# A change to a kernel

A Trainium2 kernel in raw Bass. Each change is traced through the code before it is run; then its result is given, and at the end why.

## The inputs

From the reference program:

~~~python
D_MODEL = 1024
BATCH = 1
SEQ = 256
DEPTH = 2
DEC_BATCH = 8
DEC_SEQ = 1
PAST_LEN = 2048
PAGE_SIZE = 128
N_HEADS = 8
HEAD_K = D_MODEL // N_HEADS
HEAD_V = D_MODEL // N_HEADS
CHUNK = 32
CONV_W = 3
D_FF = 7 * D_MODEL // 2
N_EXPERTS = 8
TOP_K = 2
N_EVEN = (DEPTH + 1) // 2
N_ODD = DEPTH // 2
EPS = 1e-6
kernel_name = "hgrn2_shortconv_moe_hybrid_step"
F32 = jnp.float32
_drawn_inputs = setup_inputs
def setup_inputs(seed: int = 0) -> dict:
    key = jax.random.key(seed)
    ks = jax.random.split(key, 20)
    n = lambda k, s, sc: jax.random.normal(k, s, F32) * sc
    D = D_MODEL
    return {
        "x_prompt": n(ks[0], (BATCH, SEQ, D), 1.0),
        "x_sample": n(ks[1], (DEC_BATCH, DEC_SEQ, D), 1.0),
        "state_hgrn": n(ks[2], (DEC_BATCH, N_EVEN, N_HEADS, HEAD_K, HEAD_V), 0.5),
        "state_conv": n(ks[3], (DEC_BATCH, N_ODD, CONV_W - 1, D), 1.0),
        "norm_mix": 1.0 + n(ks[4], (DEPTH, D), 0.02),
        "norm_ffn": 1.0 + n(ks[5], (DEPTH, D), 0.02),
        "norm_final": 1.0 + n(ks[6], (D,), 0.02),
        "hgrn_w_in": n(ks[7], (N_EVEN, D, 4 * D), D ** -0.5),
        "hgrn_lb": n(ks[8], (DEPTH + 1, D), 0.1),
        "hgrn_g_norm": 1.0 + n(ks[9], (N_EVEN, D), 0.02),
        "hgrn_w_out": n(ks[10], (N_EVEN, D, D), D ** -0.5),
        "conv_w_in": n(ks[11], (N_ODD, D, 3 * D), D ** -0.5),
        "conv_w": n(ks[12], (N_ODD, CONV_W, D), CONV_W ** -0.5),
        "conv_w_out": n(ks[13], (N_ODD, D, D), D ** -0.5),
        "ffn_w1": n(ks[14], (N_EVEN, D, D_FF), D ** -0.5),
        "ffn_w3": n(ks[15], (N_EVEN, D, D_FF), D ** -0.5),
        "ffn_w2": n(ks[16], (N_EVEN, D_FF, D), D_FF ** -0.5),
        "moe_router": n(ks[17], (N_ODD, D, N_EXPERTS), D ** -0.5),
        "moe_w1": n(ks[18], (N_ODD, N_EXPERTS, D, D_FF), D ** -0.5),
        "moe_w3": n(jax.random.fold_in(ks[19], 0), (N_ODD, N_EXPERTS, D, D_FF), D ** -0.5),
        "moe_w2": n(jax.random.fold_in(ks[19], 1), (N_ODD, N_EXPERTS, D_FF, D), D_FF ** -0.5),
    }
def setup_inputs(seed=0):
    import zlib
    import numpy as np
    out = dict(_drawn_inputs(seed))
    spreads = {}
    factors = {}
    for name, (base, spread) in spreads.items():
        noise = np.random.default_rng([zlib.crc32(name.encode()), seed]).standard_normal(out[name].shape)
        drawn = base * np.exp(spread * noise) if base else spread * noise
        out[name] = __import__('jax').numpy.asarray(drawn.astype(out[name].dtype))
    for name, factor in factors.items():
        out[name] = (out[name] * factor).astype(out[name].dtype)
    return out
~~~

## The kernel

This version passes the check below. Parts that the changes do not touch are left out, as marked.

~~~python
from contextlib import ExitStack
import concourse.bass as bass
from concourse import mybir
ALU = mybir.AluOpType
ACT = mybir.ActivationFunctionType
AX = mybir.AxisListType
F32 = mybir.dt.float32
F32R = mybir.dt.float32r
BF16 = mybir.dt.bfloat16
I32 = mybir.dt.int32
P = 128
EPS = 1e-6
RAW = 3
SPLIT = 3
# ... lines 15 to 17 left out
def build(nc, x_prompt, x_sample, state_hgrn, state_conv, norm_mix, norm_ffn, norm_final,
# ... lines 19 to 21 left out
    D = x_prompt.shape[2]
    TP = x_prompt.shape[1]
    B = x_sample.shape[0]
    T = TP + B
    DT = D // P
    BLK = TP // P
    TT = BLK + 1
    CH = 32
    CPB = P // CH
# ... lines 31 to 33 left out
    FB = FF // FW
    E = moe_router.shape[2]
    CW = 4096
    PW = CW // 2
    rows = [P] * BLK + [B]
    C_IN, C_OUT = 0, 8
    C_FFN = C_OUT + 2
    C_CIN = C_FFN + 3 * FB
    C_COUT = C_CIN + 6
    C_MOE = C_COUT + 2
    JOB = 3 * FB
    SLOTS = 3 * P
    IN_ORDER = [2, 0, 4, 3, 1, 5, 6, 7]
    NORMS = ["mix0", "ffn0", "mix1"]
# ... lines 48 to 51 left out
    with ExitStack() as ctx:
        top = [(nc.sbuf_base + 63) // 64 * 64]
        def at(name, shape, dt, offset):
# ... lines 55 to 68 left out
        xT = keep("xT", [P, DT, T])
# ... lines 70 to 74 left out
        ident = keep("ident", [P, P])
        ones = keep("ones", [P, P])
        causal = keep("causal", [P, P])
        before = keep("before", [P, P])
        before_bf = keep("before_bf", [P, P], BF16)
        ones_bf = keep("ones_bf", [P, P], BF16)
        iota = keep("iota", [P, P])
# ... lines 82 to 86 left out
        eps = keep("eps", [P, 1])
# ... lines 88 to 131 left out
        (sq, sr), _ = region(N0, ("sq", [P, DT, T], F32), ("sr", [P, 2, T], F32))
# ... lines 133 to 137 left out
        UE = 2 + TP + 3 * B
        (zc, ue, yc, cg, cgr), o = region(
            R0, ("zc", [P, 2 * DT, T], F32), ("ue", [P, DT, UE], F32),
# ... lines 141 to 146 stand in the diff
        assert o <= xh_at
        (xs, xgh, xgl, xg, hs, hx, hth, htl), o = region(
            R0, ("xs", [P, TT, D], F32), ("xgh", [P, DT, P], F32R), ("xgl", [P, DT, P], F32R),
# ... lines 150 to 152 left out
        (lg, tk, oh1, oh2, sel, sel_bf, wt, iote, base, cnt, flag, idx, pm), o = region(
            o, ("lg", [P, TT, E], F32), ("tk", [P, 14, TT], F32), ("oh1", [P, TT, E], F32),
            ("oh2", [P, TT, E], F32), ("sel", [P, TT, E], F32),
            ("sel_bf", [P, TT, E], BF16), ("wt", [P, TT, E], F32),
            ("iote", [P, E], F32), ("base", [P, E], F32),
            ("cnt", [P, E], F32), ("flag", [P, NS + 8], I32), ("idx", [P, 2, TT], I32), ("pm", [P, TT, P], F32))
# ... lines 159 to 161 left out
        (gffn,), _ = region(W2_AT + 2 * size([P, PW], F32R), ("gffn", [P, D], F32))
# ... lines 163 to 168 left out
        def bufs(q):
            b = q % SPLIT_M
            return (whi[:, b, :], wlo[:, b, :]) if b < SPLIT else (
                whi2[:, b - SPLIT, :], wlo2[:, b - SPLIT, :])
        Q = [ctx.enter_context(nc.psum_tensor(f"Q{i}", [P, 4, 512], F32)) for i in range(2)]
        sems = {}
        def sem(name):
            if name not in sems:
                sems[name] = ctx.enter_context(nc.semaphore(name))
            return sems[name]
        uses = ["x0", "x1", "vec", "in0", "ss_mix0"] + [f"in{c}" for c in range(1, 5)]
# ... lines 180 to 186 stand in the diff
                n, group = n[:-2], int(n[-1])
            place[n] = (group, taken[group])
            taken[group] += 1
# ... lines 190 to 193 left out
        def quad(name):
            return Q[place[name][0]]
# ... lines 196 to 201 left out
        def before_quad(eng, name):
            _, nth = place[name]
            if nth:
                eng.wait_ge(quad_free(name), 2 * nth)
        def let_go(name):
            return quad_free(name)
        raw_loaded = [[sem(f"raw_loaded{i}_{half}") for half in range(2)] for i in range(RAW)]
        hi_done, lo_done, used = sem("hi_done"), sem("lo_done"), sem("pieces_used")
# ... lines 210 to 246 left out
        def _(sp):
# ... lines 248 to 334 left out
            for c in range(2):
                chunk(C_COUT + c, kp(conv_w_out[0])[:, :, FW * c:FW * (c + 1)])
            def expert(w, e, k0, kn):
                tiles = w.shape[2] // P
# ... lines 339 to 345 stand in the diff
                if not isinstance(k, int):
                    rows_in(k, row)
                chunk(n, expert(moe_w1, e, 0, DT)[:, :, 0:FW], 0)
# ... lines 349 to 371 left out
            sp.wait_ge(sem(f"y_rows{BLK}"), 1)
            sp.dma_start(y_sample[:, 0, :], yrows[0:B, BLK, :]).then_inc(sem("stored"), 16)
# ... lines 374 to 376 left out
            sp.wait_ge(sem("prompt_state_out"), 32)
            sp.wait_ge(sem("conv_out"), 48)
        @block.gpsimd
        def _(pool):
            g = nc.gpsimd
            made = sem("pool_made")
            g.memset(ident[:, :], 0.0).then_inc(made, 1)
            g.memset(ones[:, :], 1.0).then_inc(made, 1)
            g.memset(causal[:, :], 1.0).then_inc(made, 1)
            g.memset(before[:, :], 1.0).then_inc(made, 1)
            g.memset(eps[:, :], EPS).then_inc(made, 1)
# ... lines 388 to 390 left out
            g.affine_select(out=ident[:, :], in_=ident[:, :], compare_op=ALU.not_equal, fill=1.0,
                            base=0, pattern=[[-1, P]], channel_multiplier=1).then_inc(made, 1)
            c3 = causal[:, :].rearrange("p (c t) -> p c t", t=CH)
            g.affine_select(out=causal[:, :], in_=causal[:, :], compare_op=ALU.is_ge, fill=0.0,
                            base=0, pattern=[[1, P]], channel_multiplier=-1).then_inc(made, 1)
            g.affine_select(out=before[:, :], in_=before[:, :], compare_op=ALU.is_gt, fill=0.0,
                            base=0, pattern=[[1, P]], channel_multiplier=-1).then_inc(made, 1)
            pool.wait_ge(made, 9)
            g.affine_select(out=c3, in_=c3, compare_op=ALU.is_ge, fill=0.0,
                            base=0, pattern=[[-CH, CPB], [0, CH]], channel_multiplier=1
# ... lines 401 to 463 left out
            spread_values(15)
            pool.wait_ge(sem("xh_out"), 6)
# ... lines 466 to 473 stand in the diff
                        out=xg_rows[:, :],
                        out_offset=bass.IndirectOffsetOnAxis(ap=idx[0:rows[t], choice, t:t + 1], axis=0),
                        in_=xs[0:rows[t], t, :], in_offset=None).then_inc(sem("dispatched"), 16)
# ... lines 477 to 484 left out
        def _(act):
            a = nc.scalar
            emitted = [0]
            def hi(p, slot, half, buf):
                n3 = (p // 2) // RAW + 1 if isinstance(p, int) else None
                if n3 is not None:
                    act.wait_ge(raw_loaded[slot][half], 16 * n3)
                    if p >= SPLIT:
                        act.wait_ge(used, p - SPLIT + 1)
                a.activation(whi[:, buf, :], raw[:, slot, PW * half:PW * (half + 1)],
                             ACT.Copy).then_inc(hi_done, 1)
            def split_to(p):
                while emitted[0] < p:
                    q = emitted[0]
                    hi(q, (q // 2) % RAW, q % 2, q % SPLIT)
                    emitted[0] += 1
            def step(p):
                split_to(p + 1 + AHEAD)
                act.wait_ge(used, p + 1)
            def squares(which, j):
                act.wait_ge(sem("x_ready_" + which), j + 1)
                a.activation(squares_of(which)[0][:, 4 * j:4 * j + 4, :], xT[:, 4 * j:4 * j + 4, :], ACT.Square
                             ).then_inc(sem("squared"), 1)
# ... lines 508 to 513 left out
            def root(which):
                act.wait_ge(sem("squares_summed"), NORMS.index(which) + 1)
                a.activation(rs[:, :], ss_bank(which)[:, 0:T], ACT.Sqrt, bias=eps[:, :],
                             scale=1.0 / D).then_inc(sem("norm_rooted"), 1)
            act.wait_ge(sem("x_turned"), 1)
            a.activation(xT[:, 0:4, :], quad("x0")[:, :, 0:T], ACT.Copy).then_inc(sem("x_ready_mix0"), 1)
            act.wait_ge(sem("x_ready_mix0"), 1)
            act.sem_inc(let_go("x0"), 2)
            split_to(1)
            act.wait_ge(sem("x_turned"), 2)
            a.activation(xT[:, 4:8, :], quad("x1")[:, :, 0:T], ACT.Copy).then_inc(sem("x_ready_mix0"), 1)
            act.wait_ge(sem("x_ready_mix0"), 2)
            act.sem_inc(let_go("x1"), 2)
            act.wait_ge(sem("vec_turned"), 1)
            a.activation(vecs[:, :], quad("vec")[:, 0, 0:NV], ACT.Copy).then_inc(sem("vecs_copied"), 1)
            act.wait_ge(sem("vecs_copied"), 1)
            high_half("mix0", 0)
            a.activation(bufT[:, :, :, :].rearrange("p d b r -> p (d b r)"),
                         quad("vec")[:, 1, 0:2 * B * DT], ACT.Copy).then_inc(sem("vecs_copied"), 1)
# ... lines 533 to 555 left out
                              U[:, NC - 1, :, :]).then_inc(sem("prompt_state_out"), 16)
# ... lines 557 to 569 left out
            def root_o(g, b):
                act.wait_ge(sem("o_summed"), 3 * g + b + 1)
                a.activation(sums_of(oroot, g, b), sums_of(osum, g, b), ACT.Sqrt, bias=eps[:, :],
                             scale=1.0 / P).then_inc(sem("o_rooted"), 1)
# ... lines 574 to 584 left out
            def forget(j):
                act.wait_ge(sem("z_ready"), 2 * j + 1)
                act.wait_ge(sem("lb_ready"), 1)
                for h in range(4 * j, 4 * j + 4):
                    a.activation(z[:, DT + h, :], z[:, DT + h, :], ACT.Identity, bias=lbs[:, 4, h:h + 1],
                                 scale=lbs[:, 5, h:h + 1]).then_inc(sem("f_ready"), 1)
# ... lines 591 to 594 left out
            def keys(j):
                act.wait_ge(sem("f_ready"), 4 * j + 4)
                a.activation(kk[:, 4 * j:4 * j + 4, :], z[:, DT + 4 * j:DT + 4 * j + 4, :], ACT.Identity,
                             bias=ones[:, 0:1], scale=-1.0).then_inc(sem("kk_ready"), 1)
# ... lines 599 to 658 left out
            act.wait_ge(used, 2 * C_OUT + 4)
# ... lines 660 to 667 left out
            def ffn_high(b, w2_used, fh=fh):
                act.wait_ge(sem("fx_ready"), b + 1)
                if w2_used is not None:
                    act.wait_ge(used, w2_used)
                a.activation(fh[:, :, :], fx[:, :, :], ACT.Copy).then_inc(sem("fh_ready"), 1)
            def hi_rel(base, reg):
                n = base // 2
                act.wait_ge(raw_loaded[n % RAW][base % 2], (reg + (n // RAW + 1)) * 16)
                act.wait_ge(used, reg * 6 + (base - SPLIT + 1))
                a.activation(whi[:, base % SPLIT, :],
                             raw[:, n % RAW, PW * (base % 2):PW * (base % 2 + 1)],
                             ACT.Copy).then_inc(hi_done, 1)
# ... lines 680 to 709 left out
            act.dma_start(gffn[:, :], norm_ffn[1:2, :].to_broadcast([P, D])).then_inc(sem("gffn_loaded"), 16)
            split_to(2 * (C_COUT - 1) + 2)
            for j in range(2):
                split_to(2 * C_CIN + 11 + j + AHEAD)
                act.wait_ge(used, 2 * C_CIN + 11 + j)
# ... lines 715 to 725 stand in the diff
            split_to(2 * C_MOE)
            M0 = 2 * C_MOE
            def hi_m(k, q0, q1, reg=None):
                for q in range(q0, q1):
# ... lines 730 to 735 left out
                    act.wait_ge(used, free)
                    a.activation(bufs(q)[0], raw[:, n % RAW, PW * (q % 2):PW * (q % 2 + 1)],
                                 ACT.Copy).then_inc(hi_done, 1)
            def early(q):
                if q < SPLIT:
                    act.wait_ge(used, M0 + q - SPLIT + 1)
                hi_m(0, q, q + 1)
            early(0)
# ... lines 744 to 773 stand in the diff
            act.wait_ge(sem("top_gap"), 1)
            a.activation(tk[:, 4, :], tk[:, 3, :], ACT.Exp).then_inc(sem("top_exp"), 1)
            act.wait_ge(sem("xl_cout"), 2)
            act.dma_start(gfin[:, :], norm_final[None, :].to_broadcast([P, D])).then_inc(sem("gfin_loaded"), 16)
            act.wait_ge(sem("moe_ready"), 1)
            def silu(nth, last):
                act.wait_ge(used, last)
                act.wait_ge(sem("hx_ready"), nth + 1)
                a.activation(hs[:, :], Q[0][:, 0, :], ACT.Silu).then_inc(sem("hs_ready"), 1)
# ... lines 783 to 789 left out
            def body(k, e, row, ahead):
                pk = k * (2 * JOB) + M0
                kb = k * FB
                def high(nth, w2_used):
                    act.wait_ge(sem("h_turned"), nth + 1)
                    act.wait_ge(used, w2_used)
# ... lines 796 to 820 left out
                act.wait_ge(used, last)
# ... lines 822 to 829 left out
            act.sem_inc(sem("all_stored"), 1)
            for t in range(TT):
# ... lines 832 to 836 left out
                a.activation(tk[0:r, 12, t:t + 1], tk[0:r, 12, t:t + 1], ACT.Sqrt, bias=eps[0:r, :],
                             scale=1.0 / D).then_inc(sem("rt_final"), 1)
        @block.vector
        def _(dve):
# ... lines 841 to 843 left out
            def then(ins):
                chained[0] += 1
                ins.then_inc(sem("dve_chain"), 1)
                dve.wait_ge(sem("dve_chain"), chained[0])
            def lo_ins(slot, half, high, low):
                v.tensor_tensor(low, raw[:, slot, PW * half:PW * (half + 1)],
                                high.bitcast(F32), ALU.subtract).then_inc(lo_done, 1)
            def split_to(p):
                while emitted[0] < p:
                    q = emitted[0]
                    dve.wait_ge(hi_done, q + 1)
                    lo_ins((q // 2) % RAW, q % 2, whi[:, q % SPLIT, :], wlo[:, q % SPLIT, :])
                    emitted[0] += 1
            def step(p):
                split_to(p + 1 + AHEAD)
                dve.wait_ge(used, p + 1)
# ... lines 860 to 875 left out
                dve.wait_ge(sem("squared"), 2 * NORMS.index(which) + j + 1)
# ... lines 877 to 880 left out
                                ).then_inc(sem("squares_added"), 1)
# ... lines 882 to 976 left out
                        dve.wait_ge(sem("prompt_state_out"), 16 * g)
# ... lines 978 to 1238 left out
            for c in range(6):
# ... lines 1240 to 1245 left out
                if kind == 0:
                    then(v.tensor_tensor(zcc[:, ds, :], quad(name)[:, :, 0:T], rstd4, ALU.mult))
                    dve.sem_inc(let_go(name), 2)
                    then(v.tensor_tensor(zcc[:, ds, :], zcc[:, ds, :], rstd4, ALU.mult))
                elif kind == 1:
# ... lines 1251 to 1256 left out
                    dve.sem_inc(let_go(name), 2)
# ... lines 1258 to 1272 left out
                    if j == 1:
                        v.tensor_copy(cg[:, :, 0:2], ue[:, :, TP:S0]).then_inc(sem("cg_ready"), 1)
                        v.tensor_copy(cg[:, :, 2:2 + B], ues[:, :, :, 2]).then_inc(sem("cg_ready"), 1)
                else:
                    dve.wait_ge(sem("ycr"), 2 * j + 2)
                    v.tensor_tensor(xn[:, ds, :], zb[:, ds, :], quad(name)[:, :, 0:T], ALU.mult
                                    ).then_inc(sem("by"), 2)
                    dve.wait_ge(sem("by"), 2 * j + 2)
                    dve.sem_inc(let_go(name), 2)
# ... lines 1282 to 1309 stand in the diff
            then(v.tensor_copy(lg[0:B, BLK, :], quad("route")[0:B, 0, BLK * E:TT * E]))
            def bc(t):
# ... lines 1312 to 1317 stand in the diff
                then(v.tensor_reduce(tk[:, 2, :], wt[:, :, :], AX.X, ALU.max))
                then(v.tensor_tensor(oh[:, :, :], wt[:, :, :], bc(tk[:, 2, :]), ALU.is_equal))
                if n == 0:
                    then(v.scalar_tensor_tensor(out=lg[:, :, :], in0=oh[:, :, :], scalar=-3e38,
                                                in1=lg[:, :, :], op0=ALU.mult, op1=ALU.add))
# ... lines 1323 to 1342 stand in the diff
                                ALU.subtract).then_inc(sem("xgl_ready"), 1)
            dve.wait_ge(sem("rank_mm"), 1)
            rk = quad("route")[:, 0, 0:TT * E].rearrange("p (t e) -> p t e", e=E)
            then(v.scalar_tensor_tensor(out=tk[:, 13, :], in0=rk[:, :, 0], scalar=1.0, in1=sel[:, :, 0],
                                        op0=ALU.add, op1=ALU.mult))
# ... lines 1348 to 1369 stand in the diff
            dve.sem_inc(sem("top_gap"), 1)
            for c in (1, 2):
                then(v.tensor_scalar(flag[:, c * E:(c + 1) * E], cnt[:, :], float(P * c), None,
                                     ALU.is_gt))
            then(v.tensor_reduce(tk[:, 2, 0:1], cnt[:, :], AX.X, ALU.max))
            then(v.tensor_scalar(flag[:, NS:NS + 1], tk[:, 2, 0:1], float(P), None, ALU.is_gt))
            dve.sem_inc(sem("hx_ready"), 1)
            dve.sem_inc(sem("y_copied"), 1)
# ... lines 1378 to 1383 stand in the diff
            dve.wait_ge(sem("top_exp"), 1)
            then(v.tensor_scalar(tk[:, 5, :], tk[:, 4, :], 1.0, None, ALU.add))
            then(v.reciprocal(tk[:, 6, :], tk[:, 5, :]))
            then(v.tensor_tensor(tk[:, 7, :], tk[:, 4, :], tk[:, 6, :], ALU.mult))
            M0 = 2 * C_MOE
            def lo_m(k, q0, q1, reg=None):
                for q in range(q0, q1):
                    w = k * (2 * JOB) + (M0 + q + 1)
                    dve.wait_ge(hi_done, w if reg is None else w + reg * 6)
                    lo_ins((q // 2) % RAW, q % 2, *bufs(q))
            def mul(nth, last):
                dve.wait_ge(used, last)
# ... lines 1396 to 1404 left out
            def body(k, e, row, ahead):
                pk = k * (2 * JOB) + M0
                kb = k * FB
                def low(nth):
                    dve.wait_ge(sem("hth_ready"), nth + 1)
                    v.tensor_tensor(htl[:, :, :].rearrange("p a s -> p (a s)"), Q[0][:, 2, :],
                                    hth[:, :, :].rearrange("p a s -> p (a s)").bitcast(F32),
                                    ALU.subtract).then_inc(sem("htl_ready"), 1)
# ... lines 1413 to 1435 left out
            dve.wait_ge(sem("xr_ready"), 2 * TT)
            dve.wait_ge(sem("gfin_loaded"), 16)
            for t in range(TT):
# ... lines 1439 to 1446 left out
                dve.sem_inc(sem("combined"), 1)
# ... lines 1448 to 1455 left out
        def _(pe):
            t_ = nc.tensor
# ... lines 1458 to 1474 left out
            def sum_squares(which):
                before_quad(pe, "ss_" + which)
                pe.wait_ge(sem("squares_added"), 2 * NORMS.index(which) + 2)
# ... lines 1478 to 1481 left out
                mm.then_inc(sem("squares_summed"), 1)
            def three(out, w, lo, wslice, xhi, xlo, start, stop, **kw):
# ... lines 1484 to 1501 stand in the diff
                    for k in range(4):
                        kt = 4 * half + k
                        c = k * FW + j * P
# ... lines 1505 to 1510 stand in the diff
                return quad(f"rec{g}")
            def scores(g):
# ... lines 1513 to 1580 left out
            def read_state(h):
# ... lines 1582 to 1586 left out
                for b in range(B):
                    m, j = b // 4, b % 4
                    mm = t_.matmul(rec(g)[CH * j:CH * j + 2, 3, P * (h % 4):P * (h % 4 + 1)],
                                   qs[:, h, b, 1 - m:3 - m], st_of(h)[:, b, :], start=(m == 0), stop=(m == 1),
                                   skip_group_check=True)
# ... lines 1592 to 1698 left out
            def up(q, base, reg):
                for half in range(2):
# ... lines 1701 to 1704 left out
                    else:
                        pe.wait_ge(lo_done, reg * 6 + (p + 1))
                    norm = "ffn0" if reg is None and q == 0 and half == 1 else None
                    project_half(p % SPLIT, half, (QA, QB)[q], norm).then_inc(used, 1)
            def down(base, b, reg, fh=fh, fl=fl):
                pe.wait_ge(lo_done, base + 2 if reg is None else reg * 6 + (base + 2))
                pe.wait_ge(sem("fl_ready"), b + 1)
                for j in range(2):
# ... lines 1713 to 1721 left out
                    else:
                        mm.then_inc(used, 2)
# ... lines 1724 to 1743 left out
            def last_down(base):
                pe.wait_ge(sem("fl_ready"), FB)
                for half in range(2):
                    pe.wait_ge(lo_done, base + half + 1)
                    for j in range(2):
                        pe.wait_ge(sem("x_added"), 2 * FB - 1 + j)
                        for d in range(4):
                            for k in range(2 * half, 2 * half + 2):
                                c = (k % 2) * D + (4 * j + d) * P
                                mm = three((QA, QB)[j][:, d, 0:T], whi, wlo,
                                           (slice(None), (base + half) % SPLIT, slice(c, c + P)),
                                           fh_last[:, k, :], fl_last[:, k, :], k == 0, k == 3)
                        if j == 0 and half == 1:
# ... lines 1757 to 1787 stand in the diff
                        out = quad("xt")[0:r, t, P * d:P * (d + 1)] if j else \
                            quad("route")[0:r, 1 + t, P * d:P * (d + 1)]
# ... lines 1790 to 1796 stand in the diff
                out = quad("route")[:, 0, E * u:E * (u + 1)]
                for s in range(min(u, TT)):
                    r = rows[s]
                    mm = t_.matmul(out, ones_bf[0:r, :], sel_bf[0:r, s, :], start=(s == 0),
                                   stop=(u == TT and s == TT - 1))
                if u < TT:
# ... lines 1803 to 1826 stand in the diff
                        w = slice(FW * c, FW * (c + 1))
                        out = Q[0][:, bank, :]
                        t_.matmul(out, xgh[:, kt, :], high[:, w], start=(kt == 0), stop=False)
                        t_.matmul(out, xgh[:, kt, :], low[:, w], start=False, stop=False)
                        mm = t_.matmul(out, xgl[:, kt, :], high[:, w], start=False,
                                       stop=(kt == DT - 1))
                    mm.then_inc(used, 1)
            def turn_rows(k):
                pe.wait_ge(sem("xg_loaded"), k * 16)
                for d in range(DT):
                    mm = t_.transpose(Q[1][:, 2 + d // 4, P * (d % 4):P * (d % 4 + 1)],
                                      xg[:, P * d:P * (d + 1)], ident[:, :])
                mm.then_inc(sem("xg_turned"), 1)
# ... lines 1840 to 1849 stand in the diff
            def body(k, e, row, ahead):
                def turn(nth):
                    pe.wait_ge(sem("hx_ready"), nth + 2)
                    for c in range(4):
                        mm = t_.transpose(Q[0][:, 2, P * c:P * (c + 1)], hx[:, P * c:P * (c + 1)],
                                          ident[:, :])
                    mm.then_inc(sem("h_turned"), 1)
                def down_m(nth, q, reg, begin, last):
                    pe.wait_ge(sem("htl_ready"), nth + 1)
                    for half in range(2):
# ... lines 1860 to 1871 left out
                        mm.then_inc(used, 1)
# ... lines 1873 to 1889 left out
                up_m(1, k, q + 2, None)
                if ahead:
                    turn_rows(k + 1)
# ... lines 1893 to 1899 stand in the diff
                    down_m(kb + (FB - 1), q + 10, None, False, True)
                else:
# ... lines 1902 to 1925 left out
~~~

## The check

Each version is built for the chip and then run in the instruction-level simulator with its race detector on. The run must end, and the outputs must be finite and agree with the reference within bounds. A version can fail by a data race, a semaphore race, a deadlock, NaN or inf, wrong values, a read of memory that it has not written, or a refusal by the build. The simulator fills memory that was never written with NaN and refuses most reads of bytes that still belong to an earlier tile.

## Change 1, to the kernel above

~~~diff
--- before.py
+++ after.py
@@ -141,6 +141,7 @@
             ("yc", [P, DT, UE - 2], F32), ("cg", [P, DT, 2 + B], F32), ("cgr", [2 + B, D], F32))
         assert o <= N0
         conv_end = o
+        sqx = sq
         (xr,), o = region(xh_at, ("xr", [P, TT, D], F32))
         assert o <= xh_at + 2 * size([P, DT, T], F32)
         (ybuf, gfin), o = region(xn_at, ("ybuf", [P, D], F32), ("gfin", [P, D], F32))
@@ -180,7 +181,7 @@
         uses += ["rec0@0", "in5@1", "in6@1", "in7@1", "rec1@0", "out00@1", "out01@1",
                  "out10@0", "out11@1", "up0@0", "ss_ffn0@1", "up1@1"]
         uses += ["cin0", "ss_mix1"] + [f"cin{c}" for c in range(1, 6)]
-        uses += ["cg@1", "cout0", "cout1", "route", "xt"]
+        uses += ["cg@0", "cout0@0", "cout1", "route", "xt"]
         place, taken, group = {}, [0, 0], 0
         for n in uses:
             if "@" in n:
@@ -339,7 +340,7 @@
                 return w[0].rearrange("e (k p) n -> p (e k) n", p=P)[:, bass.ds(e * tiles + k0, kn), :]
             def rows_in(k, row):
                 sp.wait_ge(sem("dispatched"), 2 * TT * 16)
-                sp.wait_ge(sem("xg_turned"), k)
+                sp.wait_ge(sem("xg_turned"), k + 1)
                 sp.dma_start(xg[:, :], xg_rows[bass.ds(row, P), :]).then_inc(sem("xg_loaded"), 16)
             def head(k, e, row):
                 n = k * JOB + C_MOE
@@ -466,8 +467,15 @@
             pool.wait_ge(sem("xl_out"), 6)
             g.memset(zeros[:, :], 0.0).then_inc(sem("zeros_made"), 1)
             pool.wait_ge(sem("zero_filled"), 32 * (FB - 1))
+            pool.wait_ge(sem("gffn_loaded"), 16)
+            for t in range(TT):
+                r = rows[t]
+                pool.wait_ge(sem("xr_ready"), t + 1)
+                g.tensor_tensor(xs[0:r, t, 0:512], xr[0:r, t, 0:512], gffn[0:r, 0:512], ALU.mult
+                                ).then_inc(sem("xs_gained"), 1)
             pool.wait_ge(sem("idx_ready"), 1)
             for t in range(TT):
+                pool.wait_ge(sem("xs_low"), t + 1)
                 pool.wait_ge(sem("xs_ready"), t + 1)
                 for choice in range(2):
                     g.indirect_dma_start(
@@ -715,11 +723,12 @@
                 act.wait_ge(sem("by"), 2 * j + 2)
                 a.activation(xh[:, 4 * j:4 * j + 4, :], xn[:, 4 * j:4 * j + 4, :], ACT.Copy
                              ).then_inc(sem("xh_cout"), 1)
-            act.wait_ge(sem("cg_turned"), 1)
-            a.activation(cgr[:, :].rearrange("r (j n) -> r j n", j=2), quad("cg")[0:2 + B, 0:2, :],
-                         ACT.Copy).then_inc(sem("cg_rows"), 1)
-            act.wait_ge(sem("cg_rows"), 1)
-            act.sem_inc(let_go("cg"), 2)
+                if j == 0:
+                    act.wait_ge(sem("cg_turned"), 1)
+                    a.activation(cgr[:, :].rearrange("r (j n) -> r j n", j=2), quad("cg")[0:2 + B, 0:2, :],
+                                 ACT.Copy).then_inc(sem("cg_rows"), 1)
+                    act.wait_ge(sem("cg_rows"), 1)
+                    act.sem_inc(let_go("cg"), 2)
             act.dma_start(conv_prompt[0, 0], cgr[0:2, :]).then_inc(sem("conv_out"), 16)
             act.dma_start(conv_sample[:, 0, 1, :], cgr[2:2 + B, :]).then_inc(sem("conv_out"), 16)
             act.dma_start(conv_sample[:, 0, 0, :], state_conv[:, 0, 1, :]).then_inc(sem("conv_out"), 16)
@@ -744,30 +753,44 @@
             def row_half(t, j):
                 r = rows[t]
                 return (quad("route")[0:r, 1 + t, :] if j == 0 else quad("xt")[0:r, t, :])
-            act.wait_ge(sem("rt_cleared"), 1)
-            for j in range(2):
+            def row_squares(j):
+                act.wait_ge(sem("x_ready_ffn1"), 4 * j + 1)
+                a.activation(sqx[:, 4 * j:4 * j + 4, :], xT[:, 4 * j:4 * j + 4, :], ACT.Square
+                             ).then_inc(sem("squared"), 1)
+            def rows_out(j):
                 act.wait_ge(sem("xt_turned"), j + 1)
                 for t in range(TT):
-                    r = rows[t]
-                    a.activation(xs[0:r, t, 512 * j:512 * (j + 1)], row_half(t, j), ACT.Square,
-                                 accum_out=tk[0:r, 9 + j, t:t + 1]).then_inc(sem("row_squares"), 1)
-                if j == 0:
-                    early(1)
-            act.wait_ge(sem("ss_rows"), 1)
-            a.activation(tk[:, 10, :], tk[:, 9, :], ACT.Sqrt, bias=eps[:, :], scale=1.0 / D
-                         ).then_inc(sem("rt_ffn1"), 1)
-            act.wait_ge(used, 2 * C_COUT + 4)
-            for t in range(TT):
-                for j in range(2):
                     a.activation(xr[0:rows[t], t, 512 * j:512 * (j + 1)], row_half(t, j), ACT.Copy
                                  ).then_inc(sem("xr_ready"), 1)
+            act.wait_ge(sem("rt_cleared"), 1)
+            row_squares(0)
+            early(1)
+            row_squares(1)
+            act.wait_ge(used, 2 * C_COUT + 4)
+            rows_out(0)
+            act.wait_ge(sem("squares_summed"), len(NORMS) + 1)
+            for r, ts in ((P, slice(0, BLK)), (B, slice(BLK, TT))):
+                a.activation(tk[0:r, 10, ts], quad("xt")[0:r, 3, ts], ACT.Sqrt, bias=eps[0:r, :], scale=1.0 / D
+                             ).then_inc(sem("rt_ffn1"), 1)
+            act.wait_ge(sem("rstd_ready"), 1)
+            for t in range(TT):
+                r = rows[t]
+                act.wait_ge(sem("xs_gained"), t + 1)
+                a.activation(xs[0:r, t, 0:512], xs[0:r, t, 0:512], ACT.Copy, scale=tk[0:r, 11, t:t + 1]
+                             ).then_inc(sem("xs_low"), 1)
+            rows_out(1)
             early(2)
+            def gathered_half(half):
+                act.wait_ge(sem("xg_turned"), half + 1)
+                a.activation(xgh[:, 4 * half:4 * half + 4, :].rearrange("p d s -> p (d s)"),
+                             Q[0][:, 2 + half, :], ACT.Copy).then_inc(sem("xgh_ready"), 1)
             def gathered(k):
-                act.wait_ge(sem("xg_turned"), k + 1)
+                act.wait_ge(sem("xg_turned"), k + 2)
                 act.wait_ge(used, k * (2 * JOB) + (M0 - 4))
                 a.activation(xgh[:, :, :].rearrange("p (j d) s -> p j (d s)", j=2), Q[1][:, 2:4, :],
                              ACT.Copy).then_inc(sem("xgh_ready"), 1)
-            gathered(0)
+            gathered_half(0)
+            gathered_half(1)
             act.wait_ge(sem("conv_out"), 48)
             for q in range(SPLIT, AHEAD_M):
                 early(q)
@@ -1282,28 +1305,39 @@
                     if j == 0:
                         step(p + 2)
                     low_cout(j)
-            for c in range(2):
-                if c == 0:
-                    step(2 * C_COUT)
-                    step(2 * C_COUT + 1)
+            step(2 * C_COUT)
+            step(2 * C_COUT + 1)
+            then(v.tensor_tensor(xT[:, 0:4, :], xT[:, 0:4, :], quad("cout0")[:, :, 0:T], ALU.add))
+            dve.sem_inc(let_go("cout0"), 2)
+            dve.sem_inc(sem("x_ready_ffn1"), 1)
+            dve.wait_ge(hi_done, 2 * C_MOE + 1)
+            lo_ins(0, 0, *bufs(0))
+            dve.wait_ge(sem("conv_out"), 48)
+            dve.wait_ge(sem("prompt_state_out"), 32)
+            v.memset(tk[:, 9:11, :], 0.5).then_inc(sem("rt_cleared"), 1)
+            then(v.memset(lg[:, :, :], 0.0))
+            then(v.tensor_scalar(iote[:, :], iota[:, 0:E], -1.0, float(E), ALU.mult, ALU.add))
+            then(v.tensor_scalar(base[:, :], iota[:, 0:E], float(SLOTS), None, ALU.mult))
+            then(v.tensor_copy(before_bf[:, :], before[:, :]))
+            then(v.tensor_copy(ones_bf[:, :], ones[:, :]))
+            def add_row_squares(j):
+                dve.wait_ge(sem("squared"), 2 * len(NORMS) + j + 1)
+                n = 4 * j
+                then(v.tensor_tensor(sqx[:, n:n + 2, :], sqx[:, n:n + 2, :], sqx[:, n + 2:n + 4, :], ALU.add))
+                v.tensor_tensor(sqx[:, n, :], sqx[:, n, :], sqx[:, n + 1, :], ALU.add
+                                ).then_inc(sem("squares_added"), 1)
+            add_row_squares(0)
+            split_to(2 * C_MOE)
+            for d in range(4):
+                if d < 3:
+                    dve.wait_ge(sem("cout1_group"), d + 1)
                 else:
-                    split_to(2 * C_MOE)
                     dve.wait_ge(used, 2 * C_COUT + 4)
-                then(v.tensor_tensor(xT[:, 4 * c:4 * c + 4, :], xT[:, 4 * c:4 * c + 4, :],
-                                     quad(f"cout{c}")[:, :, 0:T], ALU.add))
-                dve.sem_inc(let_go(f"cout{c}"), 2)
-                dve.sem_inc(sem("x_ready_ffn1"), 1)
-                if c == 0:
-                    dve.wait_ge(hi_done, 2 * C_MOE + 1)
-                    lo_ins(0, 0, *bufs(0))
-                    dve.wait_ge(sem("conv_out"), 48)
-                    dve.wait_ge(sem("prompt_state_out"), 32)
-                    v.memset(tk[:, 9:11, :], 0.5).then_inc(sem("rt_cleared"), 1)
-                    then(v.memset(lg[:, :, :], 0.0))
-                    then(v.tensor_scalar(iote[:, :], iota[:, 0:E], -1.0, float(E), ALU.mult, ALU.add))
-                    then(v.tensor_scalar(base[:, :], iota[:, 0:E], float(SLOTS), None, ALU.mult))
-                    then(v.tensor_copy(before_bf[:, :], before[:, :]))
-                    then(v.tensor_copy(ones_bf[:, :], ones[:, :]))
+                v.tensor_tensor(xT[:, 4 + d, :], xT[:, 4 + d, :], quad("cout1")[:, d, 0:T], ALU.add
+                                ).then_inc(sem("x_ready_ffn1"), 1)
+            dve.wait_ge(sem("x_ready_ffn1"), 5)
+            dve.sem_inc(let_go("cout1"), 2)
+            add_row_squares(1)
             dve.wait_ge(sem("lg_mm"), 1)
             then(v.tensor_copy(lg[:, 0:BLK, :], quad("route")[:, 0, 0:BLK * E].rearrange(
                 "p (t e) -> p t e", e=E)))
@@ -1312,6 +1346,10 @@
                 return t.unsqueeze(2).to_broadcast([P, TT, E])
             iob = iote[:, :].unsqueeze(1).to_broadcast([P, TT, E])
             for n, oh in ((0, oh1), (1, oh2)):
+                if n == 1:
+                    dve.wait_ge(sem("rt_ffn1"), 2)
+                    then(v.reciprocal(tk[:, 11, :], tk[:, 10, :]))
+                    dve.sem_inc(sem("rstd_ready"), 1)
                 then(v.tensor_reduce(tk[:, n, :], lg[:, :, :], AX.X, ALU.max))
                 then(v.tensor_tensor(wt[:, :, :], lg[:, :, :], bc(tk[:, n, :]), ALU.is_equal))
                 then(v.tensor_tensor(wt[:, :, :], wt[:, :, :], iob, ALU.mult))
@@ -1323,20 +1361,22 @@
             then(v.tensor_tensor(sel[:, :, :], oh1[:, :, :], oh2[:, :, :], ALU.add))
             then(v.tensor_copy(sel_bf[:, :, :], sel[:, :, :]))
             dve.sem_inc(sem("sel_ready"), 1)
-            dve.wait_ge(sem("row_squares"), 2 * TT)
-            then(v.tensor_tensor(tk[:, 9, :], tk[:, 9, :], tk[:, 10, :], ALU.add))
-            dve.sem_inc(sem("ss_rows"), 1)
             def early(q):
                 dve.wait_ge(hi_done, 2 * C_MOE + q + 1)
                 lo_ins((q // 2) % RAW, q % 2, *bufs(q))
             def dispatch(t):
                 r = rows[t]
-                dve.wait_ge(sem("xr_ready"), 2 * t + 2)
-                v.scalar_tensor_tensor(out=xs[0:r, t, :], in0=xr[0:r, t, :],
-                                       scalar=tk[0:r, 11, t:t + 1], in1=gffn[0:r, :],
+                v.scalar_tensor_tensor(out=xs[0:r, t, 512:D], in0=quad("xt")[0:r, t, :],
+                                       scalar=tk[0:r, 11, t:t + 1], in1=gffn[0:r, 512:D],
                                        op0=ALU.mult, op1=ALU.mult).then_inc(sem("xs_ready"), 1)
+            def gathered_half(half):
+                dve.wait_ge(sem("xgh_ready"), half + 1)
+                v.tensor_tensor(xgl[:, 4 * half:4 * half + 4, :].rearrange("p d s -> p (d s)"),
+                                Q[0][:, 2 + half, :],
+                                xgh[:, 4 * half:4 * half + 4, :].rearrange("p d s -> p (d s)").bitcast(F32),
+                                ALU.subtract).then_inc(sem("xgl_ready"), 1)
             def gathered(k):
-                dve.wait_ge(sem("xgh_ready"), k + 1)
+                dve.wait_ge(sem("xgh_ready"), k + 2)
                 v.tensor_tensor(xgl[:, :, :].rearrange("p (j d) s -> p j (d s)", j=2),
                                 Q[1][:, 2:4, :],
                                 xgh[:, :, :].rearrange("p (j d) s -> p j (d s)", j=2).bitcast(F32),
@@ -1348,22 +1388,22 @@
             for t in range(TT):
                 v.tensor_scalar(pm[:, t, :], iota[:, :], 1.0, tk[:, 13, t:t + 1], ALU.add, ALU.is_equal
                                 ).then_inc(sem("pm_ready"), 1)
-            dve.wait_ge(sem("rt_ffn1"), 1)
-            then(v.reciprocal(tk[:, 11, :], tk[:, 10, :]))
+            then(v.tensor_tensor(lg[:, :, :], rk, base[:, :].unsqueeze(1).to_broadcast([P, TT, E]),
+                                 ALU.add))
+            then(v.tensor_copy(cnt[:, :], quad("route")[:, 0, TT * E:(TT + 1) * E]))
+            dve.sem_inc(sem("ranks_read"), 1)
             dve.wait_ge(sem("gffn_loaded"), 16)
+            dve.wait_ge(sem("xt_turned"), 2)
             for t in range(TT):
                 dispatch(t)
-            then(v.tensor_tensor(lg[:, :, :], rk, base[:, :].unsqueeze(1).to_broadcast([P, TT, E]),
-                                 ALU.add))
+            early(1)
+            gathered_half(0)
             for choice, oh in ((0, oh1), (1, oh2)):
                 then(v.tensor_tensor(wt[:, :, :], lg[:, :, :], oh[:, :, :], ALU.mult))
                 then(v.tensor_reduce(tk[:, 7 + choice, :], wt[:, :, :], AX.X, ALU.add))
                 then(v.tensor_copy(idx[:, choice, :], tk[:, 7 + choice, :]))
             dve.sem_inc(sem("idx_ready"), 1)
-            then(v.tensor_copy(cnt[:, :], quad("route")[:, 0, TT * E:(TT + 1) * E]))
-            dve.sem_inc(sem("ranks_read"), 1)
-            early(1)
-            gathered(0)
+            gathered_half(1)
             early(2)
             then(v.tensor_tensor(tk[:, 3, :], tk[:, 1, :], tk[:, 0, :], ALU.subtract))
             then(v.tensor_tensor(tk[:, 3, :], tk[:, 3, :], tk[:, 11, :], ALU.mult))
@@ -1378,6 +1418,7 @@
             dve.sem_inc(sem("y_stored"), 16)
             dve.sem_inc(sem("flags"), 1)
             dve.wait_ge(sem("xs_ready"), TT)
+            dve.wait_ge(sem("xr_ready"), 2 * TT)
             dve.sem_inc(sem("moe_ready"), 1)
             for q in range(3, AHEAD_M):
                 early(q)
@@ -1484,18 +1525,18 @@
                 t_.matmul(out, w[wslice], xhi, start=start, stop=False, **kw)
                 t_.matmul(out, w[wslice], xlo, start=False, stop=False, **kw)
                 return t_.matmul(out, lo[wslice], xhi, start=False, stop=stop, **kw)
-            def project(n, name, ready, norm=None, between=None, per_half=1, at=2):
+            def project(n, name, ready, norm=None, between=None, per_half=1, at=2, groups=None):
                 before_quad(pe, name)
                 for half in range(2):
                     p = 2 * n + half
                     pe.wait_ge(lo_done, p + 1)
                     if ready:
                         pe.wait_ge(sem(ready), (half + 1) * per_half)
-                    mm = project_half(p % SPLIT, half, quad(name), norm if half else None, at)
+                    mm = project_half(p % SPLIT, half, quad(name), norm if half else None, at, groups if half else None)
                     mm.then_inc(used, 1)
                     if half == 0 and between:
                         between()
-            def project_half(buf, half, q, norm=None, at=2):
+            def project_half(buf, half, q, norm=None, at=2, groups=None):
                 for j in range(4):
                     if j == at and norm:
                         sum_squares(norm)
@@ -1505,6 +1546,8 @@
                         mm = three(q[:, j, 0:T], whi, wlo,
                                    (slice(None), buf, slice(c, c + P)), xh[:, kt, :], xl[:, kt, :],
                                    kt == 0, kt == DT - 1)
+                    if groups and j < 3:
+                        mm.then_inc(sem(groups), 1)
                 return mm
             zq, zf, zv = z[:, 0:DT, :], z[:, DT:2 * DT, :], z[:, 2 * DT:3 * DT, :]
             def rec(g):
@@ -1757,31 +1800,43 @@
                             mm.then_inc(sem("w2_half"), 1)
                     mm.then_inc(used, 1)
             last_down(P0 + 4 + 6 * (FB - 1))
+            def turn_cg():
+                pe.wait_ge(sem("cg_ready"), 2)
+                before_quad(pe, "cg")
+                for d in range(DT):
+                    mm = t_.transpose(quad("cg")[0:2 + B, d // 4, P * (d % 4):P * (d % 4 + 1)],
+                                      cg[:, d, :], ident[:, :])
+                mm.then_inc(sem("cg_turned"), 1)
             for c in range(6):
                 if c == 0:
                     project(C_CIN, "cin0", "xl_mix1", "mix1", per_half=4)
                 else:
-                    project(C_CIN + c, f"cin{c}", None)
-            pe.wait_ge(sem("cg_ready"), 2)
-            before_quad(pe, "cg")
-            for d in range(DT):
-                mm = t_.transpose(quad("cg")[0:2 + B, d // 4, P * (d % 4):P * (d % 4 + 1)],
-                                  cg[:, d, :], ident[:, :])
-            mm.then_inc(sem("cg_turned"), 1)
+                    project(C_CIN + c, f"cin{c}", None, between=turn_cg if c == 5 else None)
+            def sum_rows():
+                pe.wait_ge(sem("squares_added"), 2 * len(NORMS) + 2)
+                for j in range(2):
+                    for t in range(TT):
+                        r = rows[t]
+                        mm = t_.matmul(quad("xt")[0:r, 3, t:t + 1], sqx[:, 4 * j, P * t:P * t + r], ones[:, 0:1],
+                                       start=(j == 0 and t == 0), stop=(j == 1), skip_group_check=True)
+                mm.then_inc(sem("squares_summed"), 1)
             def route(j):
                 pe.wait_ge(sem("x_ready_ffn1"), j + 1)
                 before_quad(pe, "xt" if j else "route")
                 if j == 0:
                     pe.wait_ge(sem("router_scaled"), 1)
-                for t in range(TT):
-                    r = rows[t]
-                    for d in range(4 * j, 4 * j + 4):
+                for d in range(4 * j, 4 * j + 4):
+                    if j == 1:
+                        pe.wait_ge(sem("x_ready_ffn1"), d - 2)
+                    for t in range(TT):
+                        r = rows[t]
                         mm = t_.matmul(quad("route")[0:r, 0, E * t:E * (t + 1)],
                                        xT[:, d, P * t:P * t + r], router[:, d, :],
                                        start=(t == 0 and d == 0),
                                        stop=(t == TT - 1 and d == DT - 1), skip_group_check=True)
                 if j == 1:
                     mm.then_inc(sem("lg_mm"), 1)
+                    sum_rows()
                 for t in range(TT):
                     r = rows[t]
                     for d in range(4):
@@ -1790,7 +1845,7 @@
                         mm = t_.transpose(out, xT[:, 4 * j + d, P * t:P * t + r], ident[:, :])
                 mm.then_inc(sem("xt_turned"), 1)
             project(C_COUT, "cout0", "xl_cout")
-            project(C_COUT + 1, "cout1", None, between=lambda: route(0))
+            project(C_COUT + 1, "cout1", None, between=lambda: route(0), groups="cout1_group")
             route(1)
             pe.wait_ge(sem("sel_ready"), 1)
             for u in range(TT + 1):
@@ -1803,24 +1858,26 @@
                     r = rows[u]
                     mm = t_.matmul(out, before_bf[0:r, :], sel_bf[0:r, u, :], start=(u == 0), stop=True)
             mm.then_inc(sem("rank_mm"), 1)
-            pe.wait_ge(sem("pm_ready"), TT)
-            pe.wait_ge(sem("xr_ready"), 2 * TT)
             M0 = 2 * C_MOE
-            for t in range(TT):
-                r = rows[t]
-                pe.wait_ge(sem("xs_ready"), t + 1)
-                for d in range(DT):
-                    mm = t_.matmul(Q[1][:, 2 + d // 4, P * (d % 4):P * (d % 4 + 1)],
-                                   xs[0:r, t, P * d:P * (d + 1)], pm[0:r, t, :],
-                                   start=(t == 0 and d % 4 == 0), stop=(t == TT - 1),
-                                   skip_group_check=True)
-            mm.then_inc(sem("xg_turned"), 1)
+            for half in range(2):
+                for t in range(TT):
+                    r = rows[t]
+                    pe.wait_ge(sem("pm_ready"), t + 1)
+                    pe.wait_ge(sem("xs_ready") if half else sem("xs_low"), t + 1)
+                    for d in range(4 * half, 4 * half + 4):
+                        mm = t_.matmul(Q[0][:, 2 + half, P * (d % 4):P * (d % 4 + 1)],
+                                       xs[0:r, t, P * d:P * (d + 1)], pm[0:r, t, :],
+                                       start=(t == 0 and d % 4 == 0), stop=(t == TT - 1),
+                                       skip_group_check=True)
+                mm.then_inc(sem("xg_turned"), 1)
             def piece(k, q, reg):
                 w = k * (2 * JOB) + (M0 + q + 1)
                 pe.wait_ge(lo_done, w if reg is None else w + reg * 6)
-            def up_m(bank, k, q, reg):
+            def up_m(bank, k, q, reg, first=False):
                 for half in range(2):
                     piece(k, q + half, reg)
+                    if first:
+                        pe.wait_ge(sem("xgl_ready"), half + 1)
                     high, low = bufs(q + half)
                     for c in range(4):
                         kt = 4 * half + c
@@ -1840,10 +1897,10 @@
             def head(k, e, row):
                 if not isinstance(k, int):
                     turn_rows(k)
+                    pe.wait_ge(sem("xgl_ready"), k + 2)
                 else:
                     pe.wait_ge(sem("ranks_read"), 1)
-                pe.wait_ge(sem("xgl_ready"), k + 1)
-                up_m(0, k, 0, None)
+                up_m(0, k, 0, None, isinstance(k, int))
                 if isinstance(k, int):
                     pe.wait_ge(sem("moe_ready"), 1)
                 up_m(1, k, 2, None)
@@ -1893,7 +1950,7 @@
                 down_m(kb + (FB - 2), q + 4, None, False, False)
                 if ahead:
                     pe.wait_ge(sem("hs_ready"), kb + FB)
-                    pe.wait_ge(sem("xgl_ready"), k + 2)
+                    pe.wait_ge(sem("xgl_ready"), k + 3)
                     up_m(0, k, q + 6, None)
                     turn(kb + (FB - 1))
                     up_m(1, k, q + 8, None)
~~~

### Trace

1. Hunks in order.
 - `sqx = sq`: squares buffer at N0, [P,8,264] F32.
 - `uses`: cg moves to quad 0, cout0 is pinned to quad 0.
 - SP `rows_in`: `xg_turned` threshold k+1.
 - Pool: writes the low half of `xs` (`xs_gained`), and dispatch also waits on `xs_low`.
 - ACT: cg copy moves into the j==0 trip; `row_squares`, `rows_out`, root from xt bank 3, scaling of the low half, `gathered_half`.
 - DVE: cout1 added per bank, `add_row_squares`, reciprocal at n==1, `dispatch` of the high half from PSUM, earlier ranks read, `gathered_half`, `moe_ready` after `xr_ready` 6.
 - PE: `groups`, `turn_cg` inside cin5, `sum_rows`, `route` reordered, gather into Q[0] banks 2 and 3, xgl thresholds +1.

2. Can `turn_cg` hang? It runs between the halves of cin5 and calls `before_quad(pe, "cg")` on quad 0. If cin5 held quad 0, PE would wait for a release that follows cin5's second half, for ever. The group-advance lines after `taken[group] += 1` are left out. Plain toggling from `up1@1` gives cin0=0, ss_mix1=1, cin1=0, cin2=1, cin3=0, cin4=1, cin5=0, which would hang. If ss names do not advance the group, cin1=1, cin2=0, cin3=1, cin4=0, cin5=1, and cg waits only on cin4. The list writes `"ss_ffn0@1", "up1@1"`, an ss name sharing the next name's quad, and the second rule also puts rec0 on 0 and in5 on 1 as pinned. The printed lines do not settle it; the second reading fits, but the risk stays.

3. The rest of cg under that reading: cg_ready 2 comes from kind 1 at j==1 (cin3). The cin4 quad is released by DVE after `by` 2, before `step(p + 2)`. ACT at j=0 waits used 2C_CIN+11, which is cin5's first half, issued before `turn_cg`. ACT then waits `cg_turned` and releases. cout0 waits for that release. No cycle.

4. cout1. PE half 1 increments `cout1_group` at j=0,1,2; `used` reaches 2C_COUT+4 at j=3. DVE d=0 waits 1, d=2 waits 3, d=3 waits used. It reads bank d while PE writes bank d+1, different banks. `x_ready_ffn1` goes 1, then 2,3,4,5; DVE waits 5 before `let_go("cout1")`. PE `route(1)` waits 2, then the quad release, then d-2 = 2..5. All are met.

5. Squares. NORMS has 3 names, so `squared` stands at 6; the new waits are 7 and 8. ACT j=0 waits `x_ready_ffn1` 1, j=1 waits 5. `early(1)` between them needs used M0-1, cout1's first half, already issued by PE. `squares_added` becomes 8 and PE waits 8; `squares_summed` becomes 4 and ACT waits 4. DVE folds four slots of each half into slot 4j, with a chain wait between the adds. Does `sqx` hit live data? The conv region ends at or below N0 by `assert o <= N0`. The MoE buffers shown, xs to pm, add to roughly 35.4 KB against the conv region's 39,296 bytes, so they end below N0 too. The addresses of xh and xl relative to N0 are left out.

6. `sum_rows` in xt bank 3: start only at j=0,t=0 clears the bank's bits in four quadrants. t=1 and t=2 then overwrite clear columns, and j=1 accumulates. This matches the Trainium skill's PSUM page on `first_mm`. Row transposes use banks 0 to 2, so ACT's read of bank 3 meets no PE write. For t=2 only 8 rows are written, and ACT reads `[0:B]` there; the rest of `tk` row 10 holds 0.5 from the memset. `route` with t inside d still starts once, at d=0,t=0.

7. Low half of `xs`. ACT `rows_out(0)` waits used 2C_COUT+4, so xh/xl under xr are finished. `xr_ready` 1..3 are the low halves; Pool waits t+1 and multiplies SBUF operands only, as GpSimd must. ACT waits `rstd_ready` and `xs_gained` t+1, scales in place, increments `xs_low`. `rstd_ready` needs DVE past `lg_mm` and `rt_ffn1` 2; both sqrt instructions increment it. Ahead of its `xs_gained` work Pool waits on nothing later than this. The final value is x*gain*rstd, as before.

8. High half: DVE reads `quad("xt")[0:r, t, :]` in `dispatch` after `xt_turned` 2. ACT `rows_out(1)` copies the same bank to xr after the same count. Nothing orders these two reads. The skill's PSUM page says even read against read on one bank × quadrant collides on hardware. No bytes are written by either, so a detector that looks for a write finds nothing; whether this one flags two readers is not shown. A real exposure, not a certain failure here.

9. Gather. PE half 0 writes Q[0] bank 2, formerly route rows t=1, after `xs_low` 1. ACT is strict FIFO and that scale follows all of `rows_out(0)`. Half 1 writes bank 3 after `xs_ready` t+1. Start falls at t=0,d%4==0, once per bank. `xg_turned` 1 then 2; ACT `gathered_half` waits 1 and 2, DVE waits `xgh_ready` 1 and 2. DVE's dispatches precede `gathered_half(0)`, so PE half 1 is never starved.

10. Head at k=0: `ranks_read` follows the reads of route bank 0 (rk into `tk` row 13, rk add and cnt copy), then `up_m` writes bank 0, each half waiting `xgl_ready` 1 and 2. lo_done M0+1 comes from the earlier lo_ins and M0+2 from `early(1)`, ahead of `gathered_half(0)`. `moe_ready` waits `xr_ready` 6 and `xs_ready` 3, covering xt banks before later Q[1] writes.

11. Counts for later k: initial increments are 2 rather than 1. At k=1 one turn gives 3; `gathered` waits k+2 = 3, DVE xgh 3, PE xgl k+2 = 3, ahead form k+3. `rows_in` at k=1 waits 2, no earlier turn of xg being needed. At k=2 it waits 3, the first turn. Consistent. The removed `row_squares` and `ss_rows` have their printed waits removed with them.

12. Pool DMA reads `xs` after both `xs_low` and `xs_ready`, and idx after `idx_ready`. `scalar_tensor_tensor` has a single PSUM tensor input, which is legal.

13. Weighing: every printed count closes. Open risks, first met first, are the quad of cin5 and the unordered double read of xt banks. The riskiest new access is PE overwriting Q[0] bank 2, closed by `pe.wait_ge(sem("xs_ready") if half else sem("xs_low"), t + 1)`. The forecast is a pass, with deadlock and a bank conflict as alternatives.

Verdict before the run: it passes the check (chance of passing: 66 in 100).

### Result

The version failed with a data race.

~~~text
PsumBankConflict: PSUM bank conflict (core 0): DVE READ(Q1) and the earlier Activation READ(Q1) both use PSUM bank 4, partitions 0-31, and nothing orders them: the earlier instruction is Activation instruction #198 and engine DVE is only synchronized with Activation instructions through #194.
Prior Instruction I-1365 : ACT Activation wait:S[xt_turned]>=2 out=[dt.float32@xr_116_set+512:[[3072, 128], [1, 512]]] in=[dt.float32@Q1_set:[[2048, 128], [1, 512]], 0, 1, 0] func=ActivationFunctionType.Copy  update:S[xr_ready]++1
Current Instruction I-2830 : DVE TensorScalarPtr wait:S[xt_turned]>=2 out=[dt.float32@xs_119_set+512:[[3072, 128], [1, 512]]] in=[dt.float32@Q1_set:[[2048, 128], [1, 512]], dt.float32@tk_128_set+33:[[42, 128], [1, 1]], dt.float32@gffn_142_set+512:[[1024, 128], [1, 512]]] op0=AluOpType.mult reverse0=False op1=AluOpType.mult reverse1=False apply_transpose=False is_tensor_scalar_addr=False is_scalar_tensor_tensor=True is_tensor_tensor_scan=False negate_second_output=False  update:S[xs_ready]++1
~~~

## Trying a fix

Step 8 found it. Bank 4 is Q1 bank 0. I-1365 is `rows_out(1)` at t=0 on ACT, I-2830 is `dispatch(0)` on DVE; both wait only for xt_turned 2. DVE is synchronized through ACT #194, short of #198. The repair must order each bank's pair.

~~~diff
--- before.py
+++ after.py
@@ -1367,4 +1367,5 @@
             def dispatch(t):
                 r = rows[t]
+                dve.wait_ge(sem("xr_ready"), TT + t + 1)
                 v.scalar_tensor_tensor(out=xs[0:r, t, 512:D], in0=quad("xt")[0:r, t, :],
                                        scalar=tk[0:r, 11, t:t + 1], in1=gffn[0:r, 512:D],
~~~

With TT = 3, `xr_ready` 4, 5 and 6 are the reads of xt banks 0, 1 and 2, so each DVE read follows ACT's read of its bank. ACT reaches them through `xs_gained` and `rstd_ready`; Pool waits on nothing after `dispatch`, and DVE raises `rstd_ready` earlier, so no cycle appears in the printed lines. All increments come from ACT in order. The residual risk is a later hazard that this stop hid, such as a left-out buffer address. Chance of passing: 85 in 100.

The patched version passed the check.

The run confirms that ordering the two reads in each bank lets the check pass; the patched version was not run on a chip. The patch cures the fault and gives up the overlap of `dispatch(t)` with ACT's copy of that bank. It makes the waits for `xt_turned` 2 and `xr_ready` 6 on DVE redundant. The forecast's "Pool waits on nothing after `dispatch`" is false: Pool then waits on `idx_ready` and `xs_ready`, though only after its `xs_gained` work.

## Why change 1 failed

The deciding rule is in the message and the Trainium skill's PSUM page: two engines on one bank and quadrant need an order, reads included.

Before the change ACT alone read the row halves that `route` puts in these banks. `dispatch` took `xr` after `dve.wait_ge(sem("xr_ready"), 2 * t + 2)`, and the change dropped both.

A chip is exposed too. The skill reports that ScalarE-read with VectorE-read raised `PSUM_COLLISION` when the streams overlapped, mostly with wrong data.

The trace in hindsight. Step 8 found the exact pair, cited the rule that counts reads against reads, and rightly left open whether the detector flags two readers. Step 13 then forecast a pass, although the missing order was certain and nothing in the check's text says that its race detector looks only for writes. It also called PE's overwrite of `Q[0]` bank 2 the riskiest new access, while the access that failed was the one of step 8.

Step 5's "roughly 35.4 KB" cannot be recounted, since some of the MoE region's shapes are not printed; the total of 39,296 bytes for the conv region does recount.

Step 2 left a possible hang through the quad of `cin5`. The patched version keeps that placement and `turn_cg` and passed, so that hang is not there.

To carry over. When an operand's source moves from an SBUF copy to the PSUM bank it was copied from, list every other engine that reads or writes that bank in the same quadrants, and require that semaphores, directly or through a chain, order the two accesses, even when neither writes the bank.
